# A change to a kernel

A Trainium2 kernel in Tile. Each change is traced through the code before it is run; then its result is given, and at the end why.

## The inputs

From the reference program:

~~~python
D_MODEL = 1024
BATCH = 1
SEQ = 1024
DEPTH = 1
GRID_W = 64
CTX_LEN = 256
HEAD_DIM = 64
ROPE_THETA = 10000.0
NORM_EPS = 1e-6
F32 = jnp.float32
A_HEADS = 4
A_QK = HEAD_DIM
A_V = 2 * HEAD_DIM
A_QBLOCK = 128
B_HEADS = 4
B_DK = HEAD_DIM // 2
B_DV = HEAD_DIM
B_GATE_RANK = 16
B_GATE_TAU = 16.0
B_CHUNK = 64
C_HEADS = 4
C_DH = HEAD_DIM
NA_ROWS = 8
NA_COLS = 16
A_WIDTH = A_HEADS * A_V
B_WIDTH = B_HEADS * B_DV
C_WIDTH = C_HEADS * C_DH
MIX_WIDTH = A_WIDTH + B_WIDTH + C_WIDTH
IN_SIZES = (A_HEADS * 2 * A_QK, A_HEADS * 2 * A_QK, A_WIDTH,
            B_HEADS * B_DK, B_HEADS * B_DK, B_WIDTH, B_WIDTH, 2 * B_GATE_RANK,
            C_WIDTH, C_WIDTH, C_WIDTH)
IN_WIDTH = sum(IN_SIZES)
N_GROUPS = 4
EXPERTS_PER_GROUP = 8
N_EXPERTS = N_GROUPS * EXPERTS_PER_GROUP
TOP_K = 2
EXPERT_HIDDEN = 512
MOE_BLOCK = 128
kernel_name = 'hybrid_prefix_diffusion_trunk'
_drawn_inputs = setup_inputs
def setup_inputs(seed: int = 0) -> dict:
    key = jax.random.key(seed)
    ks = jax.random.split(key, 23)
    D = D_MODEL
    def nrm(k, shape, s):
        return jax.random.normal(k, shape, F32) * s
    return {
        'x': nrm(ks[0], (BATCH, SEQ, D), 1.0),
        'c': nrm(ks[1], (BATCH, D), 1.0),
        'ctx': nrm(ks[2], (BATCH, CTX_LEN, D), 1.0),
        'c_ctx': nrm(ks[3], (D,), 1.0),
        'w_mod': nrm(ks[4], (DEPTH, D, 6 * D), 0.5 * D ** -0.5),
        'b_mod': nrm(ks[5], (DEPTH, 6 * D), 0.02),
        'norm1_g': 1.0 + nrm(ks[6], (DEPTH, D), 0.02),
        'norm2_g': 1.0 + nrm(ks[7], (DEPTH, D), 0.02),
        'w_in': nrm(ks[8], (DEPTH, D, IN_WIDTH), D ** -0.5),
        'w_out': nrm(ks[9], (DEPTH, MIX_WIDTH, D), MIX_WIDTH ** -0.5),
        'diff_lambda': nrm(ks[10], (DEPTH, 4, A_QK), 0.1),
        'diff_sub_g': 1.0 + nrm(ks[11], (DEPTH, A_V), 0.02),
        'gla_w_decay': nrm(ks[12], (DEPTH, 2, B_GATE_RANK, B_HEADS * B_DK), B_GATE_RANK ** -0.5),
        'gla_b_decay': nrm(ks[13], (DEPTH, 2, B_HEADS * B_DK), 0.1),
        'gla_norm_g': 1.0 + nrm(ks[14], (DEPTH, B_DV), 0.02),
        'na_rel_bias': nrm(ks[15], (DEPTH, C_HEADS, 2 * NA_ROWS - 1, 2 * NA_COLS - 1), 0.02),
        'w_router_group': nrm(ks[16], (DEPTH, D, N_GROUPS), D ** -0.5),
        'b_router_group': nrm(ks[17], (DEPTH, N_GROUPS), 0.01),
        'w_router_expert': nrm(ks[18], (DEPTH, D, N_EXPERTS), D ** -0.5),
        'b_router_expert': nrm(ks[19], (DEPTH, N_EXPERTS), 0.01),
        'w_expert_up': nrm(ks[20], (DEPTH, N_EXPERTS, D, 2 * EXPERT_HIDDEN), D ** -0.5),
        'w_expert_down': nrm(ks[21], (DEPTH, N_EXPERTS, EXPERT_HIDDEN, D), EXPERT_HIDDEN ** -0.5),
        'final_g': 1.0 + nrm(ks[22], (D,), 0.02),
    }
def setup_inputs(seed=0):
    import zlib
    import numpy as np
    out = dict(_drawn_inputs(seed))
    spreads = {}
    factors = {'norm1_g': 8.0,
     'norm2_g': 4.216,
     'diff_lambda': 3.938,
     'diff_sub_g': 29.65,
     'gla_w_decay': 2.784,
     'gla_b_decay': 7.327,
     'gla_norm_g': 8.0,
     'na_rel_bias': 184.585,
     'b_router_group': 21.416,
     'b_router_expert': 21.74,
     'final_g': 24.428}
    for name, (base, spread) in spreads.items():
        noise = np.random.default_rng([zlib.crc32(name.encode()), seed]).standard_normal(out[name].shape)
        drawn = base * np.exp(spread * noise) if base else spread * noise
        out[name] = jnp.asarray(drawn.astype(out[name].dtype))
    for name, factor in factors.items():
        out[name] = (out[name] * factor).astype(out[name].dtype)
    return out
~~~

## The kernel

This version passes the check below. Parts that the changes do not touch are left out, as marked.

~~~python
import numpy as np
from contextlib import ExitStack
import concourse.bass as bass
import concourse.tile as tile
from concourse import mybir
from concourse.bass import ds
F32 = mybir.dt.float32
F32R = mybir.dt.float32r
I32 = mybir.dt.int32
U32 = mybir.dt.uint32
AF = mybir.ActivationFunctionType
OP = mybir.AluOpType
AX = mybir.AxisListType
PSUM = bass.MemoryType.PSUM
DRAM = bass.MemoryType.DRAM
D = 1024
T = 1024
L = 256
TL = T + L
NT = 8
NTL = 10
EPS = 1e-6
E = 32
# ... lines 24 to 26 left out
RW = 14
NOV = 16
TCH = [(0, 512), (512, 512), (1024, 256)]
NSLOT = (E + NOV) * CAP
def stage_names():
    return ["mod", "proj", "b", "c", "a", "out", "route", "moe"]
def body(nc, tc, d, tap=None, upto=None):
# ... lines 34 to 38 left out
    def dmab(t, src):
        nc.sync.dma_start(t, src)
    G = ctx.enter_context(tc.tile_pool(name="G", bufs=1))
    DR = ctx.enter_context(tc.tile_pool(name="DR", bufs=1, space=DRAM))
# ... lines 43 to 50 left out
    X1 = DR.tile([T, D], F32, name="X1")
# ... lines 52 to 55 left out
    def rsqrt_steps(v, r, t, eng):
        ri, vi = r.bitcast(I32), v.bitcast(I32)
        yield eng.tensor_scalar(ri, vi, -0.5, 1597463007.0, op0=OP.mult, op1=OP.add)
        for _ in range(3):
            yield eng.tensor_mul(t, r, r)
            if eng is nc.vector:
                yield eng.scalar_tensor_tensor(t, t, -0.5, v, op0=OP.mult, op1=OP.mult)
                yield eng.scalar_tensor_tensor(r, t, 1.5, r, op0=OP.add, op1=OP.mult)
            else:
                yield eng.tensor_mul(t, t, v)
                yield eng.tensor_scalar(t, t, -0.5, 1.5, op0=OP.mult, op1=OP.add)
                yield eng.tensor_mul(r, r, t)
    def run(g):
        for _ in g:
            pass
    def rsqrt(v, r, t, eng=nc.vector):
        run(rsqrt_steps(v, r, t, eng))
# ... lines 73 to 133 left out
    def mod_sums(i, a):
        for k in range(8):
# ... lines 136 to 140 left out
            else:
# ... lines 142 to 146 left out
                else:
                    pr = scratch[k // 2 % 2 if i == 0 else k % 4]
                    nc.scalar.activation(pr, w, AF.Copy, scale=c1)
                    o = scratch[2] if i == 0 else a[1]
                    nc.gpsimd.tensor_add(o, o, pr)
# ... lines 152 to 176 left out
    def x_scale(t0, sq):
# ... lines 178 to 182 left out
        yield from rsqrt_steps(v_, rt[:, 0, t0:t1], rt[:, 1, t0:t1], nc.vector)
# ... lines 184 to 186 left out
    pq = {x: pj1.tile([128, 512], F32, name="pj") for x in QKP}
# ... lines 188 to 211 left out
    run(mod_sums(0, sums))
    run(x_scale(0, [x_square(t) for t in range(4)]))
    wh0, wl0 = load_w(QB)
    load_x(4, NTL)
    run(x_scale(4, [x_square(t) for t in range(4, 8)]))
    run(x_scale(8, [x_square(t) for t in range(8, 10)]))
# ... lines 218 to 220 left out
    for n_, (k, ci) in enumerate(steps):
# ... lines 222 to 233 left out
        if r == 5 and i < 3:
            run(more)
# ... lines 236 to 250 left out
    PJ = ExitStack()
    pj = PJ.enter_context(tc.tile_pool(name="pj", bufs=3, space=PSUM))
# ... lines 253 to 258 left out
    def proj_t(wh, wl, c, t0, n):
        ps = pj.tile([128, 512], F32, name="pj")
# ... lines 261 to 269 left out
    def proj_k(wh, wl, t, n):
        ps = pj.tile([128, 512], F32, name="pj")
# ... lines 272 to 279 left out
    def job_rb(wh, wl):
        for t in range(NT):
            ps = yield from proj_k(wh, wl, t, 256)
# ... lines 283 to 294 left out
    def job_vg(wh, wl):
        for t in range(NTL):
            ps = yield from proj_k(wh, wl, t, 288)
# ... lines 298 to 300 left out
    def job_tok(dst, off):
        def f(wh, wl):
            for t in range(NTL):
                ps = yield from proj_k(wh, wl, t, 256)
# ... lines 305 to 309 left out
    def job_c(isq):
        def f(wh, wl):
            for c in range(2):
                for t0, n in TCH[:2 if isq else 3]:
                    ps = yield from proj_t(wh, wl, c * 128, t0, n)
# ... lines 315 to 329 left out
    def job_a(isq, p):
        def f(wh, wl):
            for t0, n in TCH[:2 if isq else 3]:
                pa = yield from proj_t(wh, wl, 0, t0, n)
                yield 1.3 * n / 512
                pb = yield from proj_t(wh, wl, 128, t0, n)
                if t0 < T:
                    C_, S_ = st["cos"][:, t0:t0 + n], st["sin"][:, t0:t0 + n]
                    rs = []
                    for x, y, op in ((pa, pb, OP.subtract), (pb, pa, OP.add)):
# ... lines 340 to 344 left out
                        rs.append(t1)
# ... lines 346 to 374 left out
    def chain():
# ... lines 376 to 378 left out
        w, job, before = nxt, job_rb, None
# ... lines 380 to 388 left out
        yield from last_steps()
# ... lines 390 to 400 left out
        live = set(range(len(gens)))
# ... lines 402 to 407 left out
    run(take(8 * 2.6))
    run(take(10 * 2.9))
# ... lines 410 to 412 left out
    mm = SM.enter_context(tc.tile_pool(name="mm", bufs=1))
    PB = ExitStack()
    pb = PB.enter_context(tc.tile_pool(name="pb", bufs=1, space=PSUM))
    def gen_m():
# ... lines 417 to 423 left out
        for q in range(8):
            a = [mm.tile([128, 512], F32, name=f"acc{z}", bufs=2 - z) for z in range(2)]
            for k in range(8):
# ... lines 427 to 437 left out
                else:
                    pr = mm.tile([128, 512], F32, name="pr")
                    nc.scalar.activation(pr, wm[:, 1], AF.Copy, scale=cact[:, k, 0:1])
                    nc.gpsimd.tensor_add(a[1], a[1], pr)
# ... lines 442 to 460 left out
    def gen_s():
# ... lines 462 to 498 left out
        dmab(grow, bass.AP(tensor=d["gla_g"].tensor, offset=d["gla_g"].offset, ap=[[0, 128], [0, 4], [1, 64]]))
# ... lines 500 to 509 left out
        for z in range(2):
# ... lines 511 to 516 left out
            tot.append(t_)
            dec.append(e_)
# ... lines 519 to 521 left out
        def part(n_):
            z, (c0, c1, seq) = flat[n_]
# ... lines 524 to 536 left out
        def update(z, c, kt):
            pk = pb.tile([128, 256], F32, name="po", bufs=1)
            for h in range(4):
                nc.tensor.matmul(pk[32 * h:32 * h + 32, 0:64], lhsT=kt[:, 32 * h:32 * h + 32],
                                 rhs=vb[:, c, 64 * h:64 * h + 64], start=True, stop=True, skip_group_check=True)
            if prev[z] is None:
                cur = bs.tile([128, 64], F32, name="s0")
                nc.vector.tensor_copy(cur, pk[:, 0:64])
            else:
                after = c + 1 if z == 0 else c - 1
                if c >= 8:
                    after = 0 if z == 0 else 7
                cur = S8[z][:, after, :]
                nc.vector.scalar_tensor_tensor(cur, prev[z], dec[z][:, c, :], pk[:, 0:64], op0=OP.mult, op1=OP.add)
            prev[z] = cur
# ... lines 552 to 554 left out
        for n_, (z, (c0, c1, seq)) in enumerate(flat):
            for i, c in enumerate(seq):
# ... lines 557 to 565 left out
                if wait:
                    update(*wait)
# ... lines 568 to 571 left out
        update(*wait)
# ... lines 573 to 575 left out
    def gen_l():
# ... lines 577 to 583 left out
        for i in range(2):
            q_ = bl.tile([128, 4, N], F32, name=f"qbd{i}", bufs=1)
            nc.gpsimd.memset(q_, 0.0)
            qbd.append(q_)
# ... lines 588 to 662 left out
        def queries(g):
            qx = []
            for z in range(2):
# ... lines 666 to 675 left out
                qx.append(eqf)
            return qx
        def out(g, qx):
            AT = state["AT"]
            oB = bl.tile([128, GT, 256], F32, name="oB")
            for c in range(GT):
                cg = g * GT + c
                sb = []
                for z in range(2):
# ... lines 685 to 687 left out
                    sb.append(s_.rearrange("p h v -> p (h v)"))
# ... lines 689 to 699 left out
        def readout(g):
# ... lines 701 to 707 left out
            for n_, _ in enumerate(rsqrt_steps(sB, rB[:, 0], rB[:, 1], nc.vector)):
# ... lines 709 to 725 left out
        def late(gens):
            for g_ in gens:
                yield from g_
# ... lines 729 to 731 left out
        for n_, (g, lv, hm) in enumerate(levels):
            nxt_ = prep(*levels[n_ + 1], n_ + 1) if n_ + 1 < len(levels) else None
            yield 1
            if hm == 32:
                run(tail)
# ... lines 737 to 748 left out
    def gen_c():
# ... lines 750 to 753 left out
        def load_heads(hp_):
            kk = c2.tile([128, 2, TL], F32R, name="ckk", bufs=1)
            master = c2.tile([128, 2, 513], F32, name="master", bufs=1)
            for j in range(2):
                h = 2 * hp_ + j
                dmab(kk[:, j, :].bitcast(F32), CK[:, h])
                pr = d["rpb"][h]
                dmab(master[:, j, :], bass.AP(tensor=pr.tensor, offset=pr.offset, ap=[[31, 8], [1, 16], [1, 513]]))
# ... lines 762 to 858 left out
    def wout_lo(k, hi, lo, raw):
        nc.vector.tensor_sub(lo[:, k, :], raw, hi[:, k, :].bitcast(F32))
    def wout_hi(k, hi, raw):
        nc.scalar.copy(hi[:, k, :], raw)
    late = {}
    def wout(row, t0):
        o1, x1 = late["o1"], late["x1"]
        hi = o1.tile([128, 2, D], F32R, name="whh", bufs=2)
        lo = o1.tile([128, 2, D], F32R, name="whl", bufs=2)
        for k in range(2):
            wout_load(row + 128 * k, x1[:, t0 + k, :], late["m2"], True)
            wout_part(k, hi, lo, x1[:, t0 + k, :])
        return hi, lo
    def gen_o(rows_of, hi, lo, last=False):
        o1, x1 = late["o1"], late["x1"]
        for t in range(NT):
            mix = rows_of(t)
            mh = o1.tile([128, 2, 128], F32R, name="mh", bufs=2)
            ml = o1.tile([128, 2, 128], F32R, name="ml", bufs=2)
            nc.scalar.copy(mh, mix)
            nc.vector.tensor_sub(ml, mix, mh.bitcast(F32))
            for n in range(2):
                cs = slice(512 * n, 512 * n + 512)
                ps = pj.tile([128, 512], F32, name="pj")
                for k in range(2):
                    nc.tensor.matmul(ps, lhsT=mh[:, k, :], rhs=hi[:, k, cs], start=(k == 0), stop=False)
                    nc.tensor.matmul(ps, lhsT=mh[:, k, :], rhs=lo[:, k, cs], start=False, stop=False)
# ... lines 886 to 892 stand in the diff
    Rp = ExitStack()
    A = ExitStack()
    O1 = ExitStack()
    qtl = {}
    def load_q(t, g):
        q = qtl[t, g] = late["aq"].tile([128, 2, 4, 128], F32R, name="aq")
        for z in range(2):
            src = QS[2 * z:2 * z + 2].rearrange("z i q t -> (z i) q t")[:, 4 * g:4 * g + 4, t * 128:(t + 1) * 128]
            for half in range(2):
                dmab(q[64 * half:64 * half + 64, z].bitcast(F32), src)
    def last_steps():
        ST.__exit__(None, None, None)
        HP.__exit__(None, None, None)
        late["xp"] = xp = Xp.__enter__()
        late["tabs"] = (xp.tile([128, 192], F32, name="iot"), xp.tile([128, 2, NT], F32, name="gate"),
                        xp.tile([128, NT, 9], F32, name="gmx"), xp.tile([128, 2, NT], F32, name="eid"),
                        xp.tile([128, 2, NT], F32, name="rk"), xp.tile([128, E], I32, name="sidx"),
                        xp.tile([128, E], I32, name="gidx"), xp.tile([128, NOV], I32, name="sido"),
                        xp.tile([128, NOV], I32, name="gido"), xp.tile([1, NOV], I32, name="bexp"),
                        xp.tile([1, 1], I32, name="novt"), xp.tile([128, NT, 36], F32, name="lg"),
                        xp.tile([128, E], F32, name="run"), xp.tile([128, E], F32, name="acc"),
                        xp.tile([128, 2], I32, name="g01"))
        aps = [A.enter_context(tc.tile_pool(name=f"ap{h}", bufs=1)) for h in range(4)]
        late["aq"] = A.enter_context(tc.tile_pool(name="aq", bufs=2))
        late["x1"] = x1 = O1.enter_context(tc.tile_pool(name="x1", bufs=1)).tile([128, NT, D], F32, name="x1")
        late["o1"] = o1 = O1.enter_context(tc.tile_pool(name="o1", bufs=1))
# ... lines 919 to 921 left out
        def load_x1(t0, t1):
            for t in range(t0, t1):
                dmab(x1[:, t, :], d["x"][t * 128:(t + 1) * 128, :])
# ... lines 925 to 937 left out
        yield from g
# ... lines 939 to 954 left out
    run(gen_o(lambda t: mixC[:, :, t * 128:(t + 1) * 128], *late["wC"], True))
# ... lines 956 to 964 left out
    V = nc.vector
    a2 = A.enter_context(tc.tile_pool(name="a2", bufs=2))
    pa1 = A.enter_context(tc.tile_pool(name="pa1", bufs=1, space=PSUM))
    pa2 = A.enter_context(tc.tile_pool(name="pa2", bufs=2, space=PSUM))
    O2 = ExitStack()
    rws.extend(Rp.enter_context(tc.tile_pool(name=f"rw{i}", bufs=1, side="right")) for i in range(RE))
    w1 = O2.enter_context(tc.tile_pool(name="w1", bufs=1, side="right"))
    w2 = O2.enter_context(tc.tile_pool(name="w2", bufs=2, side="right"))
    def apt():
        return pa2.tile([128, 512], F32, name="apt")
    lamv = w1.tile([128, 4, 64], F32, name="lamv")
    dl = d["dlam"]
    dmab(lamv, bass.AP(tensor=dl.tensor, offset=dl.offset, ap=[[0, 128], [64, 4], [1, 64]]))
# ... lines 978 to 989 left out
    m2b = w2.tile([128, D], F32, name="hT", bufs=1)
    dmab(m2b, mrow(0))
    wah = w1.tile([128, 4, D], F32R, name="wah")
    wal = w1.tile([128, 4, D], F32R, name="wal")
    m3r = w1.tile([128, D], F32, name="m3r")
    m4 = w1.tile([128, D], F32, name="m4")
    dmab(m3r, mrow(1))
    dmab(m4, mrow(2))
    g2 = w2.tile([128, D], F32, name="h2")
    dmab(g2, bcast_rows(d["norm2_g"], D))
    nc.gpsimd.tensor_scalar(m4, m4, 1.0, None, op0=OP.add)
    nc.gpsimd.tensor_mul(m4, m4, g2)
    wr = w1.tile([128, 8, 36], F32, name="wr")
    dmab(wr, d["wr"])
    br = w1.tile([128, 36], F32, name="br")
    dmab(br, bcast_rows(d["br"], 36))
    cid = w1.tile([128, 2, NT], F32, name="cid")
    dmab(cid, d["dest"])
    tri = w1.tile([128, 128], F32, name="tri")
    dmab(tri, d["tri"])
    one = w1.tile([128, 128], F32, name="one")
    nc.gpsimd.memset(one, 1.0)
    nc.gpsimd.memset(run_, 0.0)
    nc.gpsimd.memset(acc, 8192.0)
    mcol = w1.tile([128, 3, 8], F32, name="mcol")
    for i in range(2):
        dmab(mcol[:, i, :], bass.AP(tensor=mrf.tensor, offset=mrf.offset + (1 + i) * D, ap=[[1, 128], [128, 8]]))
# ... lines 1017 to 1023 stand in the diff
        for k in range(8):
            nc.tensor.matmul(pl[:, :36], lhsT=one, rhs=w3[:, k, :], start=(k == 0), stop=(k == 7))
        V.tensor_add(br, pl[:, :36], br)
    PIECES = [(0, 512), (512, 512), (1024, 256)]
# ... lines 1028 to 1036 stand in the diff
            self.h, self.t = h, t
            self.s, self.p, self.spare = [None, None], [None, None], [None, None]
    def a_scores(u, m):
        q = qtl[u.t, u.h // 2]
        i = 2 * (u.h % 2) + m
        k = kk[2 * u.h + m]
        S = St[m]
        u.s[m] = sv = S[:, :TL]
        u.spare[m] = S[:, TL:]
        for o, n in PIECES:
            nc.tensor.matmul(sv[:, o:o + n], lhsT=q[:, 0, i, :], rhs=k[:, o:o + n], start=True, stop=False)
            nc.tensor.matmul(sv[:, o:o + n], lhsT=q[:, 1, i, :], rhs=k[:, o:o + n], start=False, stop=True)
        V.tensor_reduce(u.nm[:, m:m + 1], sv, axis=AX.X, op=OP.max, negate=True)
    def a_exp(u, m):
        u.p[m] = p_ = a2.tile([128, TL], F32, name=f"p{m}")
        accu = tl[u.t].ss[:, 1, u.h:u.h + 1] if m == 0 else u.nm[:, 3:4]
        nc.scalar.activation(p_, u.s[m], AF.Exp, bias=u.nm[:, m:m + 1], accum_out=accu)
    def a_mix(u):
        nm, (p0, p1) = u.nm, u.p
        V.reciprocal(nm[:, 4:5], nm[:, 3:4])
        V.scalar_tensor_tensor(nm[:, 5:6], nm[:, 4:5], neglam, tl[u.t].ss[:, 1, u.h:u.h + 1], op0=OP.mult, op1=OP.mult)
        V.scalar_tensor_tensor(p0, p1, nm[:, 5:6], p0, op0=OP.mult, op1=OP.add)
    def a_trans(u, c0, nn):
        if c0 == 0:
            u.eT = a2.tile([128, TL], F32, name="eT")
        pt = apt()
        for i in range(nn):
            k = c0 + i
            nc.tensor.transpose(pt[:, i * 128:(i + 1) * 128], u.p[0][:, k * 128:(k + 1) * 128], ident)
        nc.scalar.copy(u.eT[:, c0 * 128:(c0 + nn) * 128], pt[:, :nn * 128])
    def a_values(u, po):
        u.po = po
        for k in range(NTL):
            nc.tensor.matmul(po[:, :128], lhsT=u.eT[:, k * 128:(k + 1) * 128], rhs=va[u.h][:, k, :],
                             start=(k == 0), stop=(k == NTL - 1))
    def a_out(u):
        T_ = tl[u.t]
        if u.h == 0:
            T_.oA = w2.tile([128, 4, 128], F32, name="oA")
        nc.scalar.copy(T_.oA[:, u.h, :], u.po[:, :128])
        jk = a2.tile([128, 128], F32, name="jk")
        nc.scalar.activation(jk, T_.oA[:, u.h, :], AF.Square, accum_out=T_.ss[:, 0, u.h:u.h + 1])
    class Til:
# ... lines 1080 to 1086 stand in the diff
            ss = self.ss[:, :, a:b]
            v = self.small("nv", [4])[:, :b - a]
            r = self.small("nr", [2, 4])[:, :, :b - a]
            W = self.eng
            if W is V:
                yield V.scalar_tensor_tensor(v, ss[:, 1], EPS, ss[:, 1], op0=OP.mult, op1=OP.mult)
                yield V.scalar_tensor_tensor(v, ss[:, 0], 1.0 / 128, v, op0=OP.mult, op1=OP.add)
            else:
                yield W.tensor_mul(v, ss[:, 1], ss[:, 1])
                yield W.tensor_scalar(v, v, EPS, None, op0=OP.mult)
                yield W.tensor_scalar(r[:, 1], ss[:, 0], 1.0 / 128, None, op0=OP.mult)
                yield W.tensor_add(v, v, r[:, 1])
            yield from rsqrt_steps(v, r[:, 0], r[:, 1], W)
            for h in range(a, b):
                yield W.tensor_scalar(self.oA[:, h, :], self.oA[:, h, :], r[:, 0, h - a:h - a + 1], None, op0=OP.mult)
        def mixt(self, a=0, b=4):
            if a == 0:
                self.x1 = w2.tile([128, D], F32, name="x1t", bufs=3)
                dmab(self.x1, X1[self.t * 128:(self.t + 1) * 128, :])
            pt = apt()
            for h in range(a, b):
                nc.tensor.transpose(pt[:, h * 128:(h + 1) * 128], self.oA[:, h, :], ident)
            if a == 0:
                self.m = w2.tile([128, 512], F32, name="mT", bufs=1)
                self.mh = w2.tile([128, 512], F32R, name="mh", bufs=1)
                self.ml = w2.tile([128, 512], F32R, name="ml", bufs=1)
            cs = slice(128 * a, 128 * b)
            nc.scalar.activation(self.m[:, cs], pt[:, cs], AF.Copy, scale=gsub)
            nc.scalar.copy(self.mh[:, cs], self.m[:, cs])
        def low(self, a=0, b=4, eng=nc.gpsimd):
            cs = slice(128 * a, 128 * b)
            eng.tensor_sub(self.ml[:, cs], self.m[:, cs], self.mh[:, cs].bitcast(F32))
# ... lines 1119 to 1125 left out
        def add_x1(self, ps):
            self.h2 = w2.tile([128, D], F32, name="h2")
            self.s2 = self.small("s2h", [2])
            for n in range(2):
                cs = slice(512 * n, 512 * n + 512)
                x = self.x1[:, cs]
                V.tensor_add(x, ps[:, cs], x)
                nc.scalar.activation(self.h2[:, cs], x, AF.Square, accum_out=self.s2[:, n:n + 1])
                self.ht(n)
        def proj(self, n, ps=None):
            ps = apt()[:, :256] if ps is None else ps
            cs = slice(256 * n, 256 * n + 256)
            for k in range(4):
                a, b = self.mh[:, 128 * k:128 * k + 128], self.ml[:, 128 * k:128 * k + 128]
                nc.tensor.matmul(ps, lhsT=a, rhs=wah[:, k, cs], start=(k == 0), stop=False)
                nc.tensor.matmul(ps, lhsT=a, rhs=wal[:, k, cs], start=False, stop=False)
                nc.tensor.matmul(ps, lhsT=b, rhs=wah[:, k, cs], start=False, stop=(k == 3))
            if self.t < NT - 2:
                ev = self.small("pev", [256])
                nc.scalar.copy(ev, ps)
                nc.gpsimd.tensor_add(self.x1[:, cs], ev, self.x1[:, cs])
            else:
                V.tensor_add(self.x1[:, cs], ps, self.x1[:, cs])
        def square(self):
            self.h2 = w2.tile([128, D], F32, name="h2")
            self.s2 = self.small("s2", [1])
            nc.scalar.activation(self.h2, self.x1, AF.Square, accum_out=self.s2)
        def norm2(self):
            last = self.t == NT - 1
            W = V if last else nc.gpsimd
            h2, s2 = self.h2, self.s2
            r2 = self.r2 = self.small("r2", [2])
            x = self.x1
            if last:
                yield W.tensor_scalar(s2[:, 0:1], s2[:, 0:1], s2[:, 1:2], 1.0 / D, op0=OP.add, op1=OP.mult)
# ... lines 1161 to 1167 stand in the diff
                yield W.tensor_add(h2, h2, m3r)
                nc.gpsimd.dma_start(H2[self.t * 128:(self.t + 1) * 128, :], h2)
                nc.gpsimd.dma_start(X1[self.t * 128:(self.t + 1) * 128, :], x)
        def late_h2(self):
            h2, x, r = self.h2, self.x1, self.r2[:, 0:1]
            rows = slice(self.t * 128, (self.t + 1) * 128)
            C = 640
            for a, b in ((0, 320), (320, C)):
                nc.scalar.activation(h2[:, a:b], x[:, a:b], AF.Copy, scale=r)
                nc.gpsimd.tensor_mul(h2[:, a:b], h2[:, a:b], m4[:, a:b])
                nc.gpsimd.tensor_add(h2[:, a:b], h2[:, a:b], m3r[:, a:b])
            V.scalar_tensor_tensor(h2[:, C:], x[:, C:], r, m4[:, C:], op0=OP.mult, op1=OP.mult)
            V.tensor_add(h2[:, C:], h2[:, C:], m3r[:, C:])
            nc.scalar.dma_start(H2[rows, :], h2)
            nc.scalar.dma_start(X1[rows, :], x)
        def ht(self, g, pt=None, eng=None):
            if g == 0:
                self.hT = (w2.tile([128, D], F32, name="hT", bufs=1) if self.t < NT - 2 else
                           a2.tile([128, TL], F32, name="p1")[:, :D]).rearrange("p (a b) -> p a b", a=8)
            pt = apt() if pt is None else pt
            for i in range(4):
                k = 4 * g + i
                nc.tensor.transpose(pt[:, i * 128:(i + 1) * 128], self.x1[:, k * 128:(k + 1) * 128], ident)
            hT = self.hT[:, 4 * g:4 * g + 4, :].rearrange("p a b -> p (a b)")
            if eng is None:
                nc.scalar.copy(hT, pt)
            else:
                eng.tensor_copy(hT, pt)
        def router_mm(self, pl):
            for k in range(8):
                nc.tensor.matmul(pl[:, :36], lhsT=self.hT[:, k, :], rhs=wr[:, k, :], start=(k == 0), stop=(k == 7))
        def router_add(self, pl):
            return V.scalar_tensor_tensor(lg[:, self.t, :], pl[:, :36], self.r2[:, 0:1], br, op0=OP.mult, op1=OP.add)
        def router(self, pl):
            self.router_mm(pl)
            self.router_add(pl)
        def ttr(self, out, a, b, op0, op1, init, acc_):
            return V.tensor_tensor_reduce(out=out, in0=a, in1=b, op0=op0, op1=op1, scale=1.0, scalar=init, accum_out=acc_)
        def choose(self):
            t = self.t
            l = lg[:, t, :]
            mx, gi = gmx[:, t, 0:1], self.small("gi", [1])
            f = self.small("fm", [3, E])
            yield V.tensor_reduce(mx, l[:, 0:4], axis=AX.X, op=OP.max)
            yield V.tensor_scalar(f[:, 0, :4], l[:, 0:4], mx, -99.0, op0=OP.is_equal, op1=OP.mult)
            yield self.ttr(f[:, 0, :4], f[:, 0, :4], cio[:, :4], OP.add, OP.min, 3.0e38, gi)
            lm = self.small("lm", [E])
            yield V.tensor_scalar(lm, cgrp, gi, 3.0e38, op0=OP.is_equal, op1=OP.mult)
            yield V.scalar_tensor_tensor(lm, lm, -3.0e38, l[:, 4:], op0=OP.add, op1=OP.add)
            m1, m2 = gmx[:, t, 1:2], gmx[:, t, 2:3]
            e1_, e2_ = eid[:, 0, t:t + 1], eid[:, 1, t:t + 1]
            yield V.max(gmx[:, t, 1:9], lm)
            yield V.tensor_scalar(f[:, 0], lm, m1, -99.0, op0=OP.is_equal, op1=OP.mult)
            yield V.tensor_scalar(f[:, 1], lm, m2, -99.0, op0=OP.is_equal, op1=OP.mult)
            yield self.ttr(f[:, 0], f[:, 0], cio[:, :E], OP.add, OP.min, 3.0e38, e1_)
            yield V.tensor_add(f[:, 1], f[:, 1], cio[:, :E])
            self.oh = [self.small(f"oh{j}", [E], 3) for j in range(2)]
            self.B = [self.small(f"tB{j}", [E], 3) for j in range(2)]
            yield V.tensor_scalar(f[:, 2], f[:, 1], e1_, 999.0, op0=OP.is_equal, op1=OP.mult)
            yield V.tensor_scalar(self.oh[0], cio99, e1_, None, op0=OP.is_equal)
            yield self.ttr(f[:, 2], f[:, 2], f[:, 1], OP.add, OP.min, 3.0e38, e2_)
            yield V.tensor_scalar(self.B[0], cio99, e1_, cid[:, 0, t:t + 1], op0=OP.is_equal, op1=OP.mult)
            yield V.tensor_scalar(self.oh[1], cio99, e2_, None, op0=OP.is_equal)
        def rank0(self, pw):
            self.pre = pw[:, 0:E]
            nc.tensor.matmul(self.pre, lhsT=one, rhs=run_, start=True, stop=False)
        def rank(self, pw=None):
            if pw is not None:
                self.rank0(pw)
            for j in range(2):
                nc.tensor.matmul(self.pre, lhsT=tri, rhs=self.oh[j], start=False, stop=(j == 1))
            for j in range(2):
                nc.gpsimd.tensor_add(run_, run_, self.oh[j])
        def place(self):
# ... lines 1242 to 1248 stand in the diff
                yield V.tensor_scalar(self.A[j], cio, r[j], None, op0=OP.is_equal)
        def table(self, pt, out=None):
            for j in range(2):
                nc.tensor.matmul(pt[:, :E], lhsT=self.A[j], rhs=self.B[j], start=(j == 0), stop=(j == 1))
            V.tensor_add(acc if out is None else out, pt[:, :E], acc)
    units = [Unit(t, h) for t in range(NT) for h in range(4)]
    tl = [Til(t) for t in range(NT)]
    NU = len(units)
    queue = []
    PA, PB = 8, 1
    def pump(n):
        while queue and n:
            try:
                next(queue[0])
                n -= 1
            except StopIteration:
                queue.pop(0)
    def finish(g):
        while g in queue:
            pump(1)
    LAGS = dict(norm=1, mixt=3, p0=4, p1=5, p2=6, p3=7, norm2=7, ht0=8, ht1=9, router=10, rank=12, table=14)
    plan = {}
# ... lines 1271 to 1281 stand in the diff
            plan.setdefault(4 * t + 4 + l_, {})[k_] = tl[t]
    ET = mybir.EngineType
    with tc.manual_schedule(engines={ET.PE, ET.DVE, ET.Activation}):
        t4, t5, t6, t7 = tl[4:]
        raws = {}
        for i in range(NU + 2):
            u = units[i] if i < NU else None
            u1 = units[i - 1] if 1 <= i <= NU else None
            u2 = units[i - 2] if i >= 2 else None
            todo = plan.get(i, {})
            if u:
                if u.h == 0:
                    tl[u.t].ss = w2.tile([128, 2, 4], F32, name="ss")
                if u.h % 2 == 0 and (u.t, u.h // 2) not in qtl:
                    load_q(u.t, u.h // 2)
                u.nm = a2.tile([128, 6], F32, name="nm", bufs=4)
            if u:
                a_scores(u, 0)
            if u2:
                a_trans(u2, 0, 4)
# ... lines 1302 to 1309 stand in the diff
            if u1:
                a_mix(u1)
            if u2:
                a_trans(u2, 8, 2)
            if u:
                a_exp(u, 0)
                a_exp(u, 1)
            if 1 <= i <= 4:
                wout_hi(i - 1, wah, raws[i - 1])
            if 2 <= i <= 5:
                wout_lo(i - 2, wah, wal, raws[i - 2])
            for n in range(4):
                if f"p{n}" in todo:
                    todo[f"p{n}"].proj(n)
            if i == NU + 1:
                run(t7.norm(0, 3))
                t6.proj(3, St[1][:, 512:768])
                t6.square()
                run(t6.norm2())
# ... lines 1329 to 1334 stand in the diff
                a_out(u2)
            if "mixt" in todo:
                todo["mixt"].mixt()
                todo["mixt"].low()
            if "ht0" in todo:
                todo["ht0"].ht(0)
            if "ht1" in todo:
                todo["ht1"].ht(1)
            if "rank" in todo:
                t_ = todo["rank"]
                finish(t_.g1)
                t_.rank(u.spare[1] if u else St[0][:, TL:])
                t_.g2 = t_.place()
                queue.append(t_.g2)
            if "router" in todo:
                t_ = todo["router"]
                t_.router(apt())
                t_.g1 = t_.choose()
                queue.append(t_.g1)
            if "table" in todo:
                finish(todo["table"].g2)
                todo["table"].table(apt())
            if "norm" in todo:
                run(todo["norm"].norm())
            if "norm2" in todo:
                todo["norm2"].square()
                run(todo["norm2"].norm2())
        def side(main, fill):
            for _ in main:
                next(fill, None)
        def seq(*gens):
            for g in gens:
                yield from g
        pr, pr2 = St[1][:, 0:512], St[0][:, 1024:1536]
        spare = [St[1][:, 512:1024], St[1][:, 1024:1536]]
        def ps_():
            spare.append(spare.pop(0))
            return spare[-1]
        def tables(*tls):
            for t_ in tls:
                t_.rank(ps_())
                yield
            for t_ in tls:
                yield from t_.place()
            for t_ in tls:
                t_.table(ps_())
                yield
        def later(f):
# ... lines 1383 to 1389 stand in the diff
            next(n3)
            next(rest, None)
        t7.low(0, 3, V)
        side(n3, rest)
        t7.proj_heads(St[0], 0, 0, 3)
        t7.mixt(3, 4)
        t7.low(3, 4, V)
# ... lines 1397 to 1414 stand in the diff
        t7.rank(ps_())
        run(t7.place())
        t7.table(ps_(), sidx)
        def slot_rows(s_, g_):
            V.tensor_scalar(g_, s_, 1024 * 8 + T - 1, None, op0=OP.bitwise_and)
        V.tensor_scalar(g01, sidx[:, 0:2], T - 1, None, op0=OP.bitwise_and)
        slot_rows(sidx, gidx)
        ptot = ps_()[:, :E]
        nc.tensor.matmul(ptot, lhsT=one, rhs=run_, start=True, stop=True)
        V.tensor_copy(run_, ptot)
    A.__exit__(None, None, None)
    if upto == "out":
        out_tap("lg", lg)
        out_tap("H2", H2)
    O2.__exit__(None, None, None)
    def overflow_tables():
        def bc(ap2, n):
            return ap2[:, :, None].to_broadcast([128, NT, n])
        def rt_(name, shape, dt=F32, bufs=1):
            return e1.tile([128] + shape, dt, name=name, bufs=bufs)
        ge = rt_("ge", [NT, 4])
        V.tensor_tensor(ge, lg[:, :, 0:4], bc(gmx[:, :, 0], 4), op=OP.subtract)
        yield
        nc.scalar.activation(ge, ge, AF.Exp)
        yield
        pg = rt_("pg", [NT])
        V.tensor_reduce(pg, ge, axis=AX.X, op=OP.add)
# ... lines 1442 to 1450 left out
        V.tensor_scalar(ds_, dd, 1.0, None, op0=OP.add)
# ... lines 1452 to 1460 left out
        ci32 = rt_("ci32", [E], I32)
        V.tensor_scalar(ci32, run_, 127.0, None, op0=OP.add)
        yield
        V.tensor_scalar(ci32, ci32, 7, None, op0=OP.arith_shift_right)
        yield
        ob = rt_("ob", [E])
# ... lines 1467 to 1470 left out
        oin = rt_("oin", [E])
        one_ = rt_("one_", [E])
        nc.gpsimd.memset(one_, 1.0)
        yield
        V.tensor_tensor_scan(oin, one_, ob, 0.0, op0=OP.mult, op1=OP.add)
        yield
        oex = rt_("oex", [E])
        V.tensor_sub(oex, oin, ob)
        yield
        V.tensor_copy(novt, oin[0:1, E - 1:E])
        yield
        be = e1.tile([1, NOV, E], F32, name="be")
        V.tensor_tensor(be, oin[0:1, None, :].to_broadcast([1, NOV, E]), cio[0:1, :NOV, None].to_broadcast([1, NOV, E]),
# ... lines 1484 to 1486 left out
        V.tensor_reduce(bs, be, axis=AX.X, op=OP.add)
        yield
        V.tensor_scalar(bs, bs, float(E - 1), None, op0=OP.min)
# ... lines 1490 to 1492 left out
        OH = rt_("OH", [NT, E])
        col = rt_("col", [2, NT])
        for j in range(2):
            V.tensor_tensor(OH, cio99[:, None, :].to_broadcast([128, NT, E]), bc(eid[:, j, :], E), op=OP.is_equal)
            yield
            V.tensor_tensor(OH, OH, oex[:, None, :].to_broadcast([128, NT, E]), op=OP.mult)
# ... lines 1499 to 1506 left out
        V.tensor_scalar(ri, ri, 7, None, op0=OP.arith_shift_right)
# ... lines 1508 to 1534 left out
        V.tensor_scalar(sido, ptf, 8192.0, None, op0=OP.add)
# ... lines 1536 to 1538 left out
    rws = [Ex.enter_context(tc.tile_pool(name=f"rw{i}", bufs=1)) for i in range(RE, RW)] + rws
# ... lines 1540 to 1547 left out
    def e_load(src, n):
        out = []
        for kk in range(n):
            if early:
                raw = early.pop(0)
# ... lines 1553 to 1592 left out
    def e_scatter(py, si_, last=False):
# ... lines 1594 to 1601 left out
    blocks = [x for e in range(E) for x in ((0, e), (1, e - 1)) if x[1] >= 0] + [(1, E - 1)]
    stream = [(b, k) for b, (kind, e) in enumerate(blocks) for k in range((8, 4)[kind])]
    loaded, pieces, xs, sgs, acts, scat = {}, {}, {}, {}, {}, []
    def load_block(b):
        kind, e = blocks[b]
        src = (d["w_up"], d["w_down"])[kind][e].rearrange("(k p) f -> p k f", p=128)
# ... lines 1608 to 1616 left out
    with tc.manual_schedule(engines={ET.PE, ET.DVE, ET.Activation}):
        extra = {}
        for b, (kind, e) in enumerate(blocks):
            j0 = stream.index((b, 0))
            if kind == 1:
                before = j0 - 4 if e < E - 1 else j0
                extra.setdefault(before, []).append(("h", e, 0))
            if kind == 0 and e:
                prev = max(i for i in range(b) if blocks[i][0] == 0)
                jn = stream.index((prev + 1, 0)) if prev + 1 < b else j0
                extra.setdefault(jn + (1 if jn < j0 else 0), []).append(("x", e, 0))
                extra.setdefault(jn + (2 if jn < j0 else 0), []).append(("x", e, 1))
# ... lines 1629 to 1638 left out
        for j, (b, k) in enumerate(stream):
            kind, e = blocks[b]
            for what, e_, g in extra.get(j, ()):
# ... lines 1642 to 1644 left out
                else:
# ... lines 1646 to 1648 left out
                    if g == 1 and e_ + 2 < E:
# ... lines 1650 to 1660 left out
            if kind == 1 and k == 3:
                i_ = e_scatter(ps, sU[:, e:e + 1], e == E - 1)
                for p_ in scat:
                    tc.declare_no_dep(i_.ins, p_.ins, reason="rows of other tokens or choices")
                scat.append(i_)
# ... lines 1666 to 1668 left out
    for t in range(0, NT, 2):
        x2 = ring()
        rws.pop()
        dmab(x2, X1.rearrange("(t p) f -> p t f", p=128)[:, t:t + 2, :])
        xts += [x2[:, 0, :], x2[:, 1, :]]
    fg = ring()[:, 0, :]
    rws.pop()
    dmab(fg, bcast_rows(d["final_g"], D))
    nov = nc.values_load(novt[0:1, 0:1], min_val=0, max_val=NOV)
    with tc.For_i(0, nov, 1) as i:
        ev = nc.values_load(bexp[0:1, ds(i, 1)], engines=[mybir.EngineType.SP], min_val=0, max_val=E - 1)
# ... lines 1680 to 1688 left out
        for k, w in enumerate(e_load(d["w_up"][ds(ev, 1)].rearrange("o (k p) f -> p (o k) f", p=128), 4)):
            e_mm(pu, k, 8, split(w), x)
        e_turn(e_silu(pu), 4, *act, 0)
        py = pd.tile([128, D], F32, name="epy")
# ... lines 1693 to 1699 left out
    for t in range(NT):
        yts.append(ring())
# ... lines 1702 to 1715 left out
    def f_rsqrt(a, b):
# ... lines 1717 to 1719 left out
        yield from rsqrt_steps(s_, r3[:, 0, a:b], r3[:, 1, a:b], nc.vector)
# ... lines 1721 to 1730 left out
    with tc.manual_schedule(engines={ET.DVE}):
        for g in (f_sum(0), f_sum(1), f_rsqrt(0, 2), f_out(0), f_sum(2), f_out(1), f_sum(3), f_rsqrt(2, 4), f_out(2), f_sum(4),
                  f_out(3), f_sum(5), f_rsqrt(4, 6), f_out(4), f_sum(6), f_out(5), f_rsqrt(6, 7), f_sum(7), f_out(6),
                  f_rsqrt(7, 8), f_out(7)):
            run(g)
# ... lines 1736 to 1742 left out
for _s in _SIZES:
    _OFF.append(_OFF[-1] + _s)
def _columns():
    o = dict(zip(("qa", "ka", "va", "qb", "kb", "vb", "rb", "gb", "qn", "kn", "vn"), _OFF))
# ... lines 1747 to 1759 left out
    for _, c in parts:
        offs.append(n)
# ... lines 1762 to 1764 left out
def _constants():
# ... lines 1766 to 1775 left out
    for hm in (1, 2, 4, 8, 16):
        r = p[:, None] % 32
        masks.append((r // (2 * hm) == q[None] // (2 * hm)) & (r // hm != q[None] // hm))
# ... lines 1779 to 1792 left out
    c["iota"] = np.tile(np.concatenate([io, io[:E] - 99, io[:E] // 8 - 99]), (128, 1)).astype(f4)
# ... lines 1794 to 1796 left out
def prepare(x, c, ctx, c_ctx, w_mod, b_mod, norm1_g, norm2_g, w_in, w_out, diff_lambda, diff_sub_g, gla_w_decay,
# ... lines 1798 to 1801 left out
    o = dict(_constants())
# ... lines 1803 to 1828 left out
    o["w_up"] = con(a["w_expert_up"][0])
    o["w_down"] = con(a["w_expert_down"][0])
    return o
def kernel(**inputs):
    import concourse.bacc as bacc
    from concourse.bass_utils import run_bass_kernel_spmd
# ... lines 1835 to 1844 left out
~~~

## The check

Each version is built for the chip and then run in the instruction-level simulator with its race detector on. The run must end, and the outputs must be finite and agree with the reference within bounds. A version can fail by a data race, a semaphore race, a deadlock, NaN or inf, wrong values, a read of memory that it has not written, or a refusal by the build. The simulator fills memory that was never written with NaN and refuses most reads of bytes that still belong to an earlier tile. Tile gives a tile its slot at its first write; tiles of one tag take their slots in the order in which the code first writes them, while other ready work may be reordered; a deadlock over slots is found when the kernel is built.

## Change 1, to the kernel above

~~~diff
--- before.py
+++ after.py
@@ -886,7 +886,7 @@
                     nc.tensor.matmul(ps, lhsT=ml[:, k, :], rhs=hi[:, k, cs], start=False, stop=(k == 1))
                 nc.vector.tensor_add(x1[:, t, cs], ps, x1[:, t, cs])
                 if last and n:
-                    dmab(X1[t * 128:(t + 1) * 128, :], x1[:, t, :])
+                    nc.gpsimd.dma_start(X1[t * 128:(t + 1) * 128, :], x1[:, t, :])
                 yield 1.3
     Xp = tc.tile_pool(name="Xp", bufs=1)
     RE, rws, early = 2, [], []
@@ -1017,7 +1017,7 @@
     dmab(mcol[:, 2, :], d["g2T"])
     nc.gpsimd.tensor_scalar(mcol[:, 1, :], mcol[:, 1, :], 1.0, None, op0=OP.add)
     nc.gpsimd.tensor_mul(mcol[:, 1, :], mcol[:, 1, :], mcol[:, 2, :])
-    w3 = w2.tile([128, D], F32, name="h2")[:, :288].rearrange("p (a b) -> p a b", a=8)
+    w3 = w2.tile([128, D], F32, name="x1t", bufs=3)[:, :288].rearrange("p (a b) -> p a b", a=8)
     nc.gpsimd.tensor_mul(w3, wr, mcol[:, 0, :, None].to_broadcast([128, 8, 36]))
     nc.gpsimd.tensor_mul(wr, wr, mcol[:, 1, :, None].to_broadcast([128, 8, 36]))
     def router_bias(pl):
@@ -1028,9 +1028,6 @@
     def ring():
         rws.append(rws.pop(0))
         return rws[-1].tile([128, 2, D], F32, name="wraw")
-    for i in range(RE):
-        early.append(rws[i].tile([128, 2, D], F32, name="wraw"))
-        dmab(early[i], d["w_up"][0].rearrange("(k p) f -> p k f", p=128)[:, 2 * i:2 * i + 2, :])
     St = [pa1.tile([128, 1536], F32, name=f"S{m}") for m in range(2)]
     class Unit:
         def __init__(self, t, h):
@@ -1080,7 +1077,7 @@
         def __init__(self, t):
             self.t = t
             self.ss = None
-            self.eng = nc.gpsimd if t < NT - 1 else V
+            self.eng = nc.gpsimd if t < NT - 4 else V
         def small(self, name, shape, bufs=2):
             return w2.tile([128] + shape, F32, name=name, bufs=bufs)
         def norm(self, a=0, b=4):
@@ -1161,7 +1158,7 @@
                 yield W.tensor_scalar(s2[:, 0:1], s2[:, 0:1], EPS, None, op0=OP.add)
             else:
                 yield W.tensor_scalar(s2, s2, 1.0 / D, EPS, op0=OP.mult, op1=OP.add)
-            yield from rsqrt_steps(s2[:, 0:1], r2[:, 0:1], r2[:, 1:2], W)
+            yield from rsqrt_steps(s2[:, 0:1], r2[:, 0:1], r2[:, 1:2], V if self.t > NT - 4 else W)
             if not last:
                 yield W.tensor_scalar(h2, x, r2[:, 0:1], None, op0=OP.mult)
                 yield W.tensor_mul(h2, h2, m4)
@@ -1242,7 +1239,7 @@
             r = [rk[:, j, self.t:self.t + 1] for j in range(2)]
             self.A = [self.small(f"tA{j}", [128]) for j in range(2)]
             for j in range(2):
-                yield self.ttr(self.small("lm", [E]), self.oh[j], self.pre, OP.mult, OP.add, 0.0, r[j])
+                yield self.ttr(self.small("pj", [E], 1), self.oh[j], self.pre, OP.mult, OP.add, 0.0, r[j])
             yield V.tensor_scalar(self.B[1], cio99, eid[:, 1, self.t:self.t + 1], cid[:, 1, self.t:self.t + 1],
                                   op0=OP.is_equal, op1=OP.mult)
             for j in range(2):
@@ -1271,11 +1268,11 @@
     for t in range(NT):
         lags = dict(LAGS)
         if t == NT - 4:
-            lags.update(table=99)
+            lags = dict(norm=1, mixt=2, p0=3, p1=4, p2=5, p3=6, norm2=6, ht0=7, ht1=8, router=9, rank=11, table=12)
         if t == NT - 3:
-            lags.update(ht0=8, ht1=8, router=99, rank=99, table=99)
+            lags = dict(norm=1, mixt=2, p0=3, p1=4, p2=5, p3=5, norm2=5, ht0=6, ht1=6, router=7)
         if t == NT - 2:
-            lags = dict(norm=1, mixt=3, p0=4, p1=4)
+            lags = dict(norm=1, mixt=2, p0=3)
         if t == NT - 1:
             lags = {}
         for k_, l_ in lags.items():
@@ -1302,8 +1299,11 @@
                 a_trans(u2, 4, 4)
             if u:
                 a_scores(u, 1)
-            if i == 1:
+            if i == 3:
                 router_bias(u.spare[1])
+            if 8 <= i < 8 + RE:
+                early.append(rws[i - 8].tile([128, 2, D], F32, name="wraw"))
+                dmab(early[-1], d["w_up"][0].rearrange("(k p) f -> p k f", p=128)[:, 2 * i - 16:2 * i - 14, :])
             if i < 4:
                 raws[i] = w2.tile([128, D], F32, name="h2")
                 wout_load(128 * i, raws[i], m2b)
@@ -1329,6 +1329,7 @@
             if u2:
                 a_values(u2, apt())
             if i == NU:
+                t6.proj(1)
                 t6.proj(2)
             pump(PA + PB)
             if u2:
@@ -1383,7 +1384,8 @@
             f()
             yield
         t7.mixt(0, 3)
-        t5.router_mm(pr)
+        t6.ht(0)
+        t6.ht(1)
         rest = seq(*queue)
         n3 = t7.norm(3, 4)
         for _ in range(5):
@@ -1397,18 +1399,19 @@
         t7.proj_heads(St[0], 1, 0, 3)
         t7.proj_heads(St[0], 0, 3, 4)
         t7.proj_heads(St[0], 1, 3, 4)
-        t6.ht(0)
-        t6.ht(1)
-        fill = seq(rest, later(lambda: t5.router_add(pr)), t5.choose(), later(lambda: t4.table(ps_())))
+        t6.router_mm(pr2)
+        run(rest)
+        t5.rank(ps_())
+        fill = seq(t5.place(), later(lambda: t6.router_add(pr2)), t6.choose())
         for _ in range(12):
             next(fill, None)
         t7.add_x1(St[0])
-        t6.router_mm(pr2)
-        fill = seq(fill, later(lambda: t6.router_add(pr2)), t6.choose())
         side(t7.norm2(), fill)
         t7.router_mm(pr)
         t7.router_add(pr)
-        fill = seq(fill, tables(t5, t6))
+        run(fill)
+        t6.rank(ps_())
+        fill = seq(later(lambda: t5.table(ps_())), t6.place(), later(lambda: t6.table(ps_())))
         side(t7.choose(), fill)
         t7.late_h2()
         run(fill)
~~~

### Trace

1. Hunks in diff order:
   - `gen_o`: the store into DRAM tile `X1` moves from the sync queue to the gpsimd queue.
   - `w3`: its tag changes from `h2` to `x1t` (bufs=3), with the same `[128, D]` size.
   - `early`: two `wraw` tiles and their DMAs move from before `St` to i = 8 and 9.
   - `Til.eng`: becomes V for t >= 4.
   - `norm2`: its rsqrt goes to V for t > 4.
   - `place`: the junk output changes from tag `lm` to a new tag `pj`, `[E]`, bufs=1.
   - Lags: new values for t = 4, 5, 6 (keys norm, mixt, p0..p3, norm2, ht0, ht1, router, rank, table).
   - `router_bias`: moves from i = 1 to i = 3.
   - `t6.proj(1)`: added at i == NU.
   - Tail: `t6.ht`, `router_mm`, `rank`, `place` and `table` of t5 and t6 are reordered over `pr2` and `ps_()`.

2. `X1` store. The source is `x1[:, t, :]`, written by `nc.vector.tensor_add`, and the reader is `dmab(self.x1, X1[...])` in `mixt`. `X1` is a pool tile in DRAM, so the dependency is tracked whichever queue issues the store. The dtypes are F32 on both sides and gpsimd may issue a plain DMA. Closed.

3. `w3` and tag `x1t`. The gpsimd multiply writes `w3` before the loop, and the last read is the `rhs=w3[:, k, :]` matmul at i = 3. The first `self.x1` is written at the first mixt, 4*0+4+3 = 7. With three slots, `w3` takes 0, t0 takes 1, t1 takes 2, and t2 takes 0 at i = 15, long after i = 3. In tag `h2`, g2 takes slot 0, raws0 slot 1, raws1 slot 0 and raws2 slot 1. raws2 needs `wout_lo(0)` at i = 2, which depends only on raws0. Closed.

4. `router_bias` at i = 3. It writes `u.spare[1]`, columns 1280 onward of S1, which share a bank with the score piece at 1024..1279. Does its start flag harm those scores? They are finished (`stop=True`), and the Trainium skill's PSUM page says that `first_mm` clears bits and leaves data. The updated `br` is first read by `router_add` at i = 14. Closed.

5. `early`. At i = 8 the slice is 2*8-16 = 0 to 2, and at i = 9 it is 2 to 4. `rws` holds RE = 2 pools, indices 0 and 1. The bytes land in `early`, which `e_load` pops after the loop. Closed.

6. Engine changes. With W equal to V, `norm` takes the `scalar_tensor_tensor` branch. All operands are F32 in SBUF, legal for VectorE. For t4, `ss[:, 0]` column 3 is written by `a_out` at i = 21, just before `norm` at i = 21. The `pj` junk tile in `w2` is written once per j and never read; its 128 bytes are small growth. Closed.

7. Plan indices, from `4 * t + 4 + l_`:
   - t = 3, default LAGS: norm 17, mixt 19, p0 20, p1 21, p2 22, p3 23, norm2 23, ht0 24, ht1 25, router 26, rank 28, table 30.
   - t = 4: norm 21, mixt 22, p0 23, p1 24, p2 25, p3 26, norm2 26, ht0 27, ht1 28, router 29, rank 31, table 32.
   - t = 5: norm 25, mixt 26, p0 27, p1 28, p2/p3/norm2 29, ht0/ht1 30, router 31.
   - t = 6: norm 29, mixt 30, p0 31, then p1 and p2 at 32, p3 at 33.

   Does one key at one i get overwritten by another tile? No key repeats at an i, and the highest index is 32 of 0..33. Nothing is lost.

8. Single-buffered tiles. `mixt` makes `self.mh = w2.tile([128, 512], F32R, name="mh", bufs=1)` and writes it with `nc.scalar.copy(self.mh[:, cs], ...)`. `proj` reads `self.mh` and `self.ml` in every one of p0..p3. Does each tile's p3 stand before the next tile's mixt?
   - t0 to t1: p3 at 11, mixt at 11. Within an iteration the `for n in range(4)` proj lines stand above `mixt`. In order.
   - t4 to t5: p3 at 26, mixt at 26. In order.
   - t5 to t6: p3 at 29, mixt at 30. In order.
   - t3 to t4: p3 at 23, mixt at 22. Out of order. The old lags put mixt(t4) at 23, below p3.

9. Following i = 22. p2 of t3 is issued, then `mixt(t4)`: transposes into an `apt` tile, then the ACT write of `mT`, whose old tile has had its last reader (`low` of t3 at 19). The next ACT instruction is the first write of t4's `mh`. The only slot belongs to t3's `mh`, which is still to be read by the t3 `proj(3)` matmuls at i = 23. So that ACT copy waits for PE at i = 23.

10. Could PE reach those matmuls while ACT stands still? The loop is in `manual_schedule(engines={PE, DVE, Activation})`, so ACT cannot run later work first. At i = 23:
    - `a_scores(u, 0)` and `a_scores(u, 1)` reuse S0 and S1. Their `a_exp` of i = 22 stands above mixt on ACT, so these can run.
    - `a_trans(u2, 0, 4)` takes one `apt` slot and `a_trans(u2, 4, 4)` the other. Each is emptied by `nc.scalar.copy(u.eT..., pt)` on ACT, behind the blocked copy.
    - `a_trans(u2, 8, 2)` needs a third `apt` tile from `bufs=2`. It waits for one of those ACT copies.
    - `proj(3)` of t3 stands after `a_trans(u2, 8, 2)` in PE order.

    The circle is: ACT `mh` copy (t4), PE `proj(3)` (t3), PE transpose into a third `apt`, ACT `eT` copy, ACT `mh` copy. No member can be moved.

11. Could another slot or path open it? `mh` is per-Til as a Python attribute, but both tiles share tag `mh` in `w2`. Its explicit `bufs=1` overrides the pool's 2. The router tile of t2 at i = 22 is freed by DVE and only returns one of the same two `apt` slots. Nothing printed gives a third. `ml` has the same shape: t3's `ml` is read at 23 and t4's is written by `low` at 22.

12. Remaining places, briefly. In the tail, the pending `choose` of t5 is complete before `t5.rank`, at the latest at `run(rest)`. `t5.place` consumes `self.pre` before `t6.rank` replaces it, since `run(fill)` stands between. `ps_()` alternates two S1 banks and `pr2` lies in bank 2 of S0. `add_x1(St[0])` takes columns 0..1023, so `pr2` at 1024 is clear of it. `t6.mixt` at 30 precedes `proj(1)` at 32. No further fault is visible there.

13. Weighing. The one fault found is the mixt of tile 4 at i = 22, one iteration ahead of p3 of tile 3 at i = 23, on a one-slot tag, with ACT and PE held in code order and only two `apt` slots. It depends on no timing and should be met when the build allots slots, before any simulation. The forecast is a deadlock.

Verdict before the run: it deadlocks (chance of passing: 4 in 100).

### Result

The version deadlocked.

~~~text
DeadlockException: Deadlock detected!
Tile wraw_10179 (needed by I-10180, InstDMACopy from kernel.py::40) is waiting for a slot of tag 'wraw' (without tag= or offset=, a tile's tag is its name) of pool 'rw0' (bufs=1); all of that tag's slots are held by wraw_6962.
Tile wraw_10181 (needed by I-10182, InstDMACopy from kernel.py::40) is waiting for a slot of tag 'wraw' (without tag= or offset=, a tile's tag is its name) of pool 'rw1' (bufs=1); all of that tag's slots are held by wraw_7033.
Tile x1t_9213 (needed by I-9214, InstDMACopy from kernel.py::40) is waiting for a slot of tag 'x1t' (without tag= or offset=, a tile's tag is its name) of pool 'w2' (bufs=3); all of that tag's slots are held by x1t_8035, x1t_8345, x1t_8766.
Tile mh_8353 (needed by I-8356, InstTensorCopy from kernel.py::1112) is waiting for a slot of tag 'mh' (without tag= or offset=, a tile's tag is its name) of pool 'w2' (bufs=1); all of that tag's slots are held by mh_8043.
Tile apt_8403 (needed by I-8404, InstMatmult from kernel.py::1062) is waiting for a slot of tag 'apt' (without tag= or offset=, a tile's tag is its name) of pool 'pa2' (bufs=2); all of that tag's slots are held by apt_8381, apt_8387.
Tile aq_8905 (needed by I-8906, InstDMACopy from kernel.py::40) is waiting for a slot of tag 'aq' (without tag= or offset=, a tile's tag is its name) of pool 'aq' (bufs=2); all of that tag's slots are held by aq_8493, aq_8691.
If the tiles on a line above must be live at the same time, raise bufs= for their tag or give some of them another tag.
  line 1844, in kernel: with tile.TileContext(nc) as tc:
~~~

## Trying a fix

Steps 8 to 11 found this fault. mh_8353 is tile 4's `mh`, waiting on mh_8043, tile 3's, in the one slot of `w2`. apt_8403 is the third transpose, `a_trans(u2, 8, 2)`, behind apt_8381 and apt_8387. The `wraw`, `x1t` and `aq` lines are later waits behind that circle.

~~~diff
--- before.py
+++ after.py
@@ -1268,4 +1268,6 @@
     for t in range(NT):
         lags = dict(LAGS)
+        if t == NT - 5:
+            lags.update(p3=6)
         if t == NT - 4:
             lags = dict(norm=1, mixt=2, p0=3, p1=4, p2=5, p3=6, norm2=6, ht0=7, ht1=8, router=9, rank=11, table=12)
~~~

Tile 3's `proj(3)` moves to i = 22, where the proj lines stand above `mixt`, so its last read of `mh` and `ml` precedes tile 4's writes. Every later handover is already in order. The new risk is two projections at i = 22 over two `apt` slots, but each is emptied by its own ACT copy, as tile 5 does at i = 29. No space is added. A second fault in the reordered tail could have been hidden, though none shows. Chance of passing: 85 in 100.

The patched version passed the check.

The patched version passed the check and was not run on a chip. The patch cures the fault for the check and keeps every line of the change. It gives up the spacing of tile 3's last two projections, which now share i = 22. The code shows another place to mend, in tile 4's lags: `mixt=3`, `p0=4`, `p1=5`, with `p2` and `p3` at 6. No run tested that.

## Why change 1 failed

On a `bufs=1` tag in a manually ordered loop, where the engine that writes is held in code order, the old tile's last read must stand above the next tile's first write, unless the engine that reads can get there without the work that stands behind that write. The rule comes from the code's `bufs` and its manual order. Before the change, tile 4's `mixt` stood at i = 23, below tile 3's `proj(3)` in the same iteration.

On a chip. The build stops while the instructions are being ordered, so no program exists and nothing reaches a chip.

The trace in hindsight. The forecast was right. Step 8 decided it, by comparing each tile's `p3` with the next tile's `mixt`, and step 10 gave the full cycle; both hold, and the message agrees. One remark in step 12 is false, without effect on the forecast: `self.pre` is an attribute of each `Til`, so `t6.rank` does not replace the `pre` of t5. It sets its own, in the other bank that `ps_()` returns. The patched version keeps the other hunks and passes the check, so none of them brought a second fault that the check finds.

To carry over. When a software-pipelined schedule moves one tile's stage earlier, recompute the iteration of the previous tile's last read of every `bufs=1` tag that this stage writes, and compare code order within the iteration too. For a tag with n slots whose tiles have their last reads in the order of their first writes, compare with the tile that is n first writes back. Do it at the boundary between tiles with changed and unchanged lags.
